# A change to a kernel

A Trainium2 kernel in raw Bass. Each change is traced through the code before it is run; then its result is given, and at the end why.

## The inputs

From the reference program:

~~~python
D_MODEL = 1024
BATCH = 1
SEQ = 256
DEPTH = 2
HEAD_DIM = 64
N_HEADS_SB = 8
N_HEADS_MOBA = 8
W_SB = N_HEADS_SB * HEAD_DIM
W_MOBA = N_HEADS_MOBA * HEAD_DIM
N_BRANCH = 2
IN_COLS = 3 * W_SB + 3 * W_MOBA + N_BRANCH * D_MODEL
SB_Q_BLOCK = 128
MOBA_BLOCK = 256
MOBA_TOPK = 3
MOBA_Q_CHUNK = 16
REL_BUCKETS = 32
REL_MAX_DIST = 128
D_FF = 3584
N_EXPERTS = 8
TOP_K = 2
D_FF_EXPERT = 3584
N_DENSE = (DEPTH + 1) // 2
N_MOE = DEPTH // 2
N_MOD = 6
EPS = 1e-6
NEG_INF = -1e30
kernel_name = 'hybrid_stickbreak_moba_moe_block'
_drawn_inputs = setup_inputs
def setup_inputs(seed: int = 0) -> dict:
    key = jax.random.key(seed)
    ks = jax.random.split(key, 20)
    f32 = jnp.float32
    def w(k, shape, fan_in, mult=1.0):
        return jax.random.normal(k, shape, f32) * (mult * fan_in ** -0.5)
    def gain(k, shape):
        return 1.0 + 0.05 * jax.random.normal(k, shape, f32)
    return {
        'x': jax.random.normal(ks[0], (BATCH, SEQ, D_MODEL), f32),
        'c': jax.random.normal(ks[1], (BATCH, D_MODEL), f32),
        'w_mod': w(ks[2], (DEPTH, D_MODEL, N_MOD * D_MODEL), D_MODEL, 0.5),
        'b_mod': 0.01 * jax.random.normal(ks[3], (DEPTH, N_MOD * D_MODEL), f32),
        'g_mix_pre': gain(ks[4], (DEPTH, D_MODEL)),
        'g_mix_post': gain(ks[5], (DEPTH, D_MODEL)),
        'g_ffn_pre': gain(ks[6], (DEPTH, D_MODEL)),
        'g_ffn_post': gain(ks[7], (DEPTH, D_MODEL)),
        'w_in': w(ks[8], (DEPTH, D_MODEL, IN_COLS), D_MODEL),
        'w_proj_sb': w(ks[9], (DEPTH, W_SB, D_MODEL), W_SB),
        'w_proj_moba': w(ks[10], (DEPTH, W_MOBA, D_MODEL), W_MOBA),
        'w_out': w(ks[11], (DEPTH, D_MODEL, D_MODEL), D_MODEL),
        'rel_bias': 0.5 * jax.random.normal(ks[12], (REL_BUCKETS, N_HEADS_MOBA), f32),
        'w1_dense': w(ks[13], (N_DENSE, D_MODEL, D_FF), D_MODEL),
        'w3_dense': w(ks[14], (N_DENSE, D_MODEL, D_FF), D_MODEL),
        'w2_dense': w(ks[15], (N_DENSE, D_FF, D_MODEL), D_FF),
        'w_router': w(ks[16], (N_MOE, D_MODEL, N_EXPERTS), D_MODEL),
        'w1_moe': w(ks[17], (N_MOE, N_EXPERTS, D_MODEL, D_FF_EXPERT), D_MODEL),
        'w3_moe': w(ks[18], (N_MOE, N_EXPERTS, D_MODEL, D_FF_EXPERT), D_MODEL),
        'w2_moe': w(ks[19], (N_MOE, N_EXPERTS, D_FF_EXPERT, D_MODEL), D_FF_EXPERT),
    }
def setup_inputs(seed=0):
    import zlib
    import numpy as np
    out = dict(_drawn_inputs(seed))
    spreads = {}
    factors = {}
    for name, (base, spread) in spreads.items():
        noise = np.random.default_rng([zlib.crc32(name.encode()), seed]).standard_normal(out[name].shape)
        drawn = base * np.exp(spread * noise) if base else spread * noise
        out[name] = __import__('jax').numpy.asarray(drawn.astype(out[name].dtype))
    for name, factor in factors.items():
        out[name] = (out[name] * factor).astype(out[name].dtype)
    return out
~~~

## The kernel

This version passes the check below. Parts that the changes do not touch are left out, as marked.

~~~python
from contextlib import ExitStack
import concourse.bass as bass
from concourse import mybir
F32 = mybir.dt.float32
F32R = mybir.dt.float32r
I32 = mybir.dt.int32
ALU = mybir.AluOpType
ACT = mybir.ActivationFunctionType
AX = mybir.AxisListType.X
P = 128
D = 1024
KC = D // P
S = 256
C = S // P
DH = 64
HEADS = 8
DEPTH = 2
NB = 512
UNIT = 2048
FF = 3584
FBLK = FF // NB
# ... lines 22 to 25 left out
BLK = 10
MIX_UNITS = 28
FFN_UNITS = 6 * FBLK
RAW = 6
SPLIT = 3
LEAD = 2
MODS = 48
FIRST = 8
# ... lines 34 to 36 left out
DIST = S + P - 1
MIX0 = 0
FFN0 = MIX0 + MIX_UNITS
# ... lines 40 to 45 stand in the diff
def _ring():
    mods = iter(range(MOD_UNITS))
    order = []
    for k in range(FIRST):
        order += [("mod", next(mods)), ("unit", k)]
# ... lines 51 to 57 stand in the diff
    return order
MOD_COLUMNS = _mod_columns()
RING = _ring()
# ... lines 61 to 65 left out
def build(nc, x_d, c_d, mod_units, b_mod, g_rows, pre_units,
          rel_bias, w_router, moe_units, onehot_d, dist_scratch, xn_rows, out_d):
    with ExitStack() as ctx:
        def sb(name, shape, dt=F32):
            return ctx.enter_context(nc.sbuf_tensor(name, shape, dt))
        def sem(name):
            return ctx.enter_context(nc.semaphore(name))
        raw = sb("raw", [P, RAW, UNIT])
        whi = sb("whi", [P, SPLIT, UNIT], F32R)
        wlo = sb("wlo", [P, SPLIT, UNIT], F32R)
        condb = sb("condb", [P, D])
        x = sb("x", [P, C, D])
        hhi = sb("hhi", [P, KC, S], F32R)
        hlo = sb("hlo", [P, KC, S], F32R)
        ohi = sb("ohi", [P, KC, S], F32R)
        olo = sb("olo", [P, KC, S], F32R)
# ... lines 82 to 86 left out
        h32 = vals[:].rearrange("p b c n -> p (b c n)").rearrange("p (k t) -> p k t", k=KC)
# ... lines 88 to 92 left out
        merged = qk[:, 0:C * D].rearrange("p (c n) -> p c n", c=C)
        mtmp = qk[:, 2048:3072].rearrange("p (c n) -> p c n", c=C)
        hid = qk[:, 0:C * NB].rearrange("p (c n) -> p c n", c=C)
        silu = qk[:, C * NB:2 * C * NB].rearrange("p (c n) -> p c n", c=C)
# ... lines 97 to 100 left out
        bias = sb("bias", [P, HEADS, S])
        gate = sb("gate", [P, D])
        eb = sb("eb", [P, 2, 384])
# ... lines 104 to 108 left out
        ones = sb("ones", [P, P])
        iota = sb("iota", [P, P])
        modT = sb("modT", [P, DEPTH * MODS])
        nones = sb("nones", [P, P])
# ... lines 113 to 120 left out
        A = sb("A", [P, KC])
# ... lines 122 to 140 left out
        bank = [ps[:, i, :] for i in range(8)]
# ... lines 142 to 148 left out
        raw_full = [sem(f"raw_full{i}") for i in range(RAW)]
        hi_done = sem("hi_done")
        lo_done = sem("lo_done")
        unit_used = sem("unit_used")
        cond_in = sem("cond_in")
        mod_done = sem("mod_done")
# ... lines 155 to 160 stand in the diff
        cond_ps = sem("cond_ps")
        rel_in = sem("rel_in")
# ... lines 163 to 180 left out
        h32a = sem("h32a")
        h32b = sem("h32b")
        hhi_done = sem("hhi_done")
        hlo_done = sem("hlo_done")
        blk_evac = sem("blk_evac")
# ... lines 186 to 201 left out
        mg_evac = sem("mg_evac")
# ... lines 203 to 211 left out
        silu_done = sem("silu_done")
        g_done = sem("g_done")
# ... lines 214 to 218 left out
        yadd_done = sem("yadd_done")
# ... lines 220 to 245 left out
        def place(s):
            return RING_POS[("unit", s)] if s < MOE0 else s + MOD_UNITS
        def dma_value(s, r):
            return 16 * (place(s) // RAW + 1) + r * 16
        def slot(s):
# ... lines 251 to 274 stand in the diff
            for n, m in enumerate(MOD_COLUMNS[i]):
                tile = raw[:, pos % RAW, n * D:(n + 1) * D]
                nc.vector.scalar_tensor_tensor(tile, tile, 1.0, condb[:], ALU.mult, ALU.mult,
                                               accum_out=modT[:, m:m + 1]).then_inc(mod_done, 1)
        def stream_lo(dve, s):
            split_lo(dve, s)
            for i in MODS_AFTER[s]:
                mod_columns(dve, i)
        G_PRE = [0, 32, 8, 40]
        G_POST = [16, 48, 24, 56]
        SH = [0, 24, 48, 72]
# ... lines 286 to 290 left out
        AB = [0, 8, 9, 10]
        HI = [0, 8, 12]
# ... lines 293 to 298 stand in the diff
        STEP_AT = [16, 19, 22, 25, 28, 31, 33, 36, 38, 41]
        def y_product(eng, q, i):
            if i < (3 if q == 1 else 2):
                eng.wait_ge(yh_done, [0, 2, 5][q] + i + 1)
            else:
                eng.wait_ge(unit_used, NEXT[q + 1] - 3 + i)
        block = ctx.enter_context(nc.Block())
# ... lines 306 to 312 stand in the diff
                sp.dma_start(x[:, c, :], x_d[0, c * P:(c + 1) * P, :]).then_inc(x_in[c], 16)
# ... lines 314 to 321 stand in the diff
                sp.dma_start(raw[:, pos % RAW, :], src).then_inc(raw_full[pos % RAW], 16)
                if pos == 7:
                    sp.wait_ge(dist_sb, 1)
                    sp.dma_start(dist_scratch[:, 0:DIST], distb[:, 0:DIST]).then_inc(dist_out, 16)
                if pos == 24:
                    sp.dma_start(wr[:], w_router[0].rearrange("(k p) e -> p k e", p=P)).then_inc(wr_in, 16)
                if pos == 11:
                    sp.wait_ge(dist_out, 16)
# ... lines 330 to 365 left out
        def _(act):
            def first_norm():
                act.wait_ge(sq_done, 1)
                act.wait_ge(sq1_done, 1)
                def x_transposed(i):
                    c, half = divmod(i, 2)
                    act.wait_ge(xT_done, i + 1)
                    nc.scalar.activation(h32[:, 4 * half:4 * half + 4, c * P:(c + 1) * P],
                                         bank[i].rearrange("p (k t) -> p k t", k=4), ACT.Copy).then_inc(xT_sb, 1)
# ... lines 375 to 379 left out
                act.wait_ge(xT_sb, 4)
                for k in range(KC):
                    if k:
                        split_hi(act, k)
# ... lines 384 to 389 stand in the diff
                if q == 1:
                    act.wait_ge(yadd_done, 4 * (FBLK - 1) + i + 1)
# ... lines 392 to 399 left out
                nc.scalar.activation(scr, yacc[:, c, cols] if q == 1 else bank[Y_BANK[q][i]], ACT.Square,
                                     scale=1.0 / 32, accum_out=ss[:, i:i + 1]).then_inc(ysq_done, 1)
# ... lines 402 to 407 left out
            def hidden_a(n, c):
# ... lines 409 to 411 left out
                for k in range(4):
                    nc.scalar.activation(h32[:, k, c * P:(c + 1) * P], bank[T_BANK[n][c]][:, k * P:(k + 1) * P],
                                         ACT.Identity, scale=A[:, k:k + 1],
                                         bias=modT[:, SH[n] + k:SH[n] + k + 1]).then_inc(h32a, 1)
            def hidden_hi(n, c, half):
                cs = slice(c * P, (c + 1) * P)
                act.wait_ge(h32b if half else h32a, KC * (n - 1) + 4 * (c + 1))
                ks = slice(4 * half, 4 * half + 4)
# ... lines 420 to 431 stand in the diff
                if n < 3:
                    hidden_hi(n, 0, 0)
                    hidden_hi(n, 0, 1)
# ... lines 435 to 443 stand in the diff
                    hidden_hi(n, 1, 1)
            def mixer(l):
                base = MIX1 if l else MIX0
                def block_out(i):
# ... lines 448 to 450 left out
                    else:
                        act.wait_ge(unit_used, base + (8 if l == 0 and i == 3 else 2 * i + 2))
# ... lines 453 to 459 left out
                    if j in (0, 1, 3, 4):
                        b = [0, 1, None, 2, 3][j]
                        nc.scalar.activation(qk[:, b * D:(b + 1) * D].rearrange("p (i n) -> p i n", i=2), src, ACT.Copy,
                                             scale=DH ** -0.5 if b % 2 == 0 else 1.0).then_inc(blk_evac, 1)
# ... lines 464 to 468 left out
                def after_scores(p):
# ... lines 470 to 479 left out
                    for s in range(2):
# ... lines 481 to 484 left out
                        nc.scalar.activation(eb[:, s, S:384], eb[:, s, S:384], ACT.Exp,
                                             bias=nmx[:, 2 * s + 1:2 * s + 2],
# ... lines 487 to 510 left out
                def sigmoid(i):
                    half, branch = divmod(i, 2)
                    act.wait_ge(blk_evac, BLK * (l + 1))
                    cols = slice(branch * D + half * NB, branch * D + (half + 1) * NB)
                    nc.scalar.activation(gates[:, :, cols], gates[:, :, cols], ACT.Sigmoid).then_inc(sig_done, 1)
                def merged_hi(half):
                    for c in range(C):
                        act.wait_ge(mT_done, 4 * l + 2 * half + c + 1)
                        nc.scalar.activation(hhi[:, 4 * half:4 * half + 4, c * P:(c + 1) * P],
                                             bank[6 + c][:].rearrange("p (k t) -> p k t", k=4),
                                             ACT.Copy).then_inc(mhi_done, 1)
                for u in range(MIX_UNITS - 2):
                    if u == 4:
# ... lines 524 to 530 stand in the diff
                        for i in range(4):
                            block_out(i)
                    elif u < 20 and u % 2 == 1 and (l or u > 8):
# ... lines 534 to 548 left out
            def ffn_silu(n, t, units):
                for c in range(n):
                    act.wait_ge(unit_used, units)
                    wait_at_least(act, g_done, t * n + base_of[n])
                    nc.scalar.activation(silu[:, c, :], bank[c][:], ACT.Silu).then_inc(silu_done, 1)
            def ffn_ghi(n, t, c, out):
                act.wait_ge(gT_done, t * n + (base_of[n] + c + 1))
                nc.scalar.activation(out, bank[6 + c][:].rearrange("p (k t) -> p k t", k=4),
                                     ACT.Copy).then_inc(gh_done, 1)
# ... lines 558 to 565 left out
            nc.scalar.activation(h32[:].rearrange("p k t -> p (k t)")[:, 0:D], x[:, 0, :], ACT.Square,
                                 scale=1.0 / 32, accum_out=ss[:, 0:1]).then_inc(sq_done, 1)
            act.wait_ge(cond_ps, 1)
            nc.scalar.activation(condb[:].rearrange("p (i n) -> p i n", i=2), ps[:, 6:8, :], ACT.Silu)\
                .then_inc(cond_done, 1)
# ... lines 571 to 581 stand in the diff
                ffn_ghi(2, 0, c, dense_hidden(0, c))
            for t in range(1, FBLK):
                for j in range(6):
                    if j == 5:
                        ffn_ghi(2, t, 0, dense_hidden(t, 0))
                    split_hi(act, FFN0 + 4 + 6 * (t - 1) + j + LEAD)
# ... lines 588 to 600 left out
            def tokens(item, half):
                act.wait_ge(gath_done, item * 2 + (half + 1))
                for k in range(4 * half, 4 * half + 4):
                    src = bank[2 + half][:, (k % 4) * P:(k % 4 + 1) * P]
                    nc.scalar.activation(h32e[:, k, :], src, ACT.Identity, scale=A[:, k:k + 1],
                                         bias=modT[:, SH[3] + k:SH[3] + k + 1]).then_inc(h32e_done, 1)
# ... lines 607 to 619 left out
            def item(n, p=None):
# ... lines 621 to 630 left out
                for b in range(1 if p is None else 0, FBLK):
                    s0 = BLOCK0 + 6 * b
# ... lines 633 to 658 left out
        def _(dve):
            links = [0]
            def link(ins):
                links[0] += 1
                ins.then_inc(dve_link, 1)
                dve.wait_ge(dve_link, links[0])
            def normed(n, c):
                dve.wait_ge(rstd_done, C * n + c + 1)
                nc.vector.tensor_scalar(xn[:, c, :], x[:, c, :], rstd[:, c:c + 1], None, ALU.mult).then_inc(xn_done, 1)
            def first_norm():
                dve.wait_ge(cond_done, 1)
                mod_columns(dve, 0)
                for k in range(KC):
                    dve.wait_ge(mod_done, 2 * k + 2)
                    cols = slice(SH[0] + k, SC[0] + k + 1, KC)
                    link(nc.vector.tensor_tensor(modT[:, cols], modT[:, cols], colsM[:, cols], ALU.add))
                    nc.vector.scalar_tensor_tensor(A[:, k:k + 1], modT[:, SC[0] + k:SC[0] + k + 1], 1.0,
                                                   colsB[:, G_PRE[0] + k:G_PRE[0] + k + 1], ALU.add, ALU.mult)\
                        .then_inc(ab_done, 1)
# ... lines 678 to 687 stand in the diff
                    if k == 0:
                        dve.wait_ge(dist_ps, 1)
                        nc.vector.tensor_copy(distb[:, 0:DIST], bank[5][0:HEADS, 0:DIST]).then_inc(dist_sb, 1)
                    if k + 1 < KC:
# ... lines 692 to 714 left out
            def gated_y(q, i):
# ... lines 716 to 722 left out
                nc.vector.tensor_tensor(merged[:, c, cols], yacc[:, c, cols] if q == 1 else bank[Y_BANK[q][i]],
                                        gate[:, cols], ALU.mult).then_inc(yg_done, 1)
            def residual(q, c):
                dve.wait_ge(yg_done, 4 * q + 2 * c + 2)
                dve.wait_ge(ry_done, C * q + c + 1)
                nc.vector.scalar_tensor_tensor(x[:, c, :], merged[:, c, :], rstd[:, 4 + c:5 + c], x[:, c, :],
                                               ALU.mult, ALU.add).then_inc(x_done, 1)
            def last_add(i):
                c, half = divmod(i, 2)
                cols = slice(half * NB, (half + 1) * NB)
                y_product(dve, 1, i)
                dve.wait_ge(yadd_done, 4 * (FBLK - 1) + i)
                nc.vector.tensor_tensor(yacc[:, c, cols], yacc[:, c, cols], bank[Y_BANK[1][i]], ALU.add)\
# ... lines 736 to 741 stand in the diff
                    last_add(1)
# ... lines 743 to 751 stand in the diff
                if n < 3:
                    hidden_lo(n, 0, 0)
                    hidden_lo(n, 0, 1)
                if q == 1:
# ... lines 756 to 771 stand in the diff
                    hidden_lo(n, 1, 0)
                    hidden_lo(n, 1, 1)
            def gate_diag(q):
                dve.wait_ge(mod_done, 2 * GT_UNITS[q])
                link(nc.vector.tensor_tensor(gcol[:], modT[:, GT[q]:GT[q] + KC], colsM[:, GT[q]:GT[q] + KC], ALU.add))
                link(nc.vector.tensor_tensor(gcol[:], gcol[:], colsB[:, G_POST[q]:G_POST[q] + KC], ALU.mult))
# ... lines 778 to 780 left out
            def gate_take(q, half):
                dve.wait_ge(gps_done, 2 * q + half + 1)
                src = bank[7] if q == 1 else bank[GATE_BANK[q] + half]
                nc.vector.tensor_copy(gate[:, half * NB:(half + 1) * NB], src).then_inc(gate_sb, 1)
            def mixer(l):
# ... lines 786 to 831 left out
                        after_scores(a)
                def merge_first(half):
# ... lines 834 to 846 stand in the diff
                        nc.vector.tensor_tensor(merged[:, c, cols], merged[:, c, cols], mtmp[:, c, :], ALU.add)\
                            .then_inc(mg_evac, 1)
                def merged_lo(half):
                    for c in range(C):
                        dve.wait_ge(mhi_done, 4 * l + 2 * half + c + 1)
                        nc.vector.tensor_tensor(hlo[:, 4 * half:4 * half + 4, c * P:(c + 1) * P],
                                                bank[6 + c][:].rearrange("p (k t) -> p k t", k=4),
                                                hhi[:, 4 * half:4 * half + 4, c * P:(c + 1) * P].bitcast(F32),
                                                ALU.subtract).then_inc(mlo_done, 1)
# ... lines 856 to 862 stand in the diff
                    if u in (20, 22):
                        merge_first((u - 20) // 2)
                    if u == 23:
# ... lines 866 to 872 stand in the diff
                            gate_take(q, half)
            def ffn_g(n, t, units):
                for c in range(n):
                    dve.wait_ge(unit_used, units)
                    dve.wait_ge(silu_done, t * n + (base_of[n] + c + 1))
                    wait_at_least(dve, gT_done, t * n + base_of[n])
                    nc.vector.tensor_tensor(hid[:, c, :], silu[:, c, :], bank[(2 if n == 2 else 1) + c][:], ALU.mult)\
                        .then_inc(g_done, 1)
            def ffn_glo(n, t, c, hi, lo):
                dve.wait_ge(gh_done, t * n + (base_of[n] + c + 1))
                nc.vector.tensor_tensor(lo, bank[6 + c][:].rearrange("p (k t) -> p k t", k=4), hi.bitcast(F32),
                                        ALU.subtract).then_inc(gl_done, 1)
# ... lines 885 to 899 left out
            nc.vector.memset(nones[:], -1.0).then_inc(const, 1)
# ... lines 901 to 905 left out
            nc.vector.scalar_tensor_tensor(h32[:].rearrange("p k t -> p (k t)")[:, D:2 * D], x[:, 1, :], 1.0 / D, x[:, 1, :],
                                           ALU.mult, ALU.mult, accum_out=ss[:, 1:2]).then_inc(sq1_done, 1)
# ... lines 908 to 912 left out
            nc.vector.tensor_copy(colsB[:], bank[4][:, P:P + 64]).then_inc(cols_sb, 1)
# ... lines 914 to 924 stand in the diff
                s0 = FFN0 + 4 + 6 * t
                for j in range(6):
                    stream_lo(dve, s0 + j + LEAD)
# ... lines 928 to 1019 left out
            def item(n, p=None):
# ... lines 1021 to 1028 left out
                for b in range(1 if p is None else 0, FBLK):
                    s0 = BLOCK0 + 6 * b
# ... lines 1031 to 1086 left out
        def _(pool):
            links = [0]
            def link(ins):
                links[0] += 1
                ins.then_inc(pool_link, 1)
                pool.wait_ge(pool_link, links[0])
# ... lines 1093 to 1214 left out
        def _(pe):
            def three(out, a_hi, a_lo, b_hi, b_lo, first, last, check=True):
                kw = {} if check else {"skip_group_check": True}
                nc.tensor.matmul(out, a_hi, b_hi, start=first, stop=False, **kw)
# ... lines 1219 to 1231 stand in the diff
                for half in range(2):
                    for k in range(4):
                        kk = 4 * half + k
                        ins = nc.tensor.transpose(bank[first + half][:, k * P:(k + 1) * P],
                                                  xn[:, c, kk * P:(kk + 1) * P], ident[:])
                    ins.then_inc(xT_done, 1)
            def rows_half(s, a_hi, a_lo, kcs, out, first, last, c, between=None):
                w_hi, w_lo = unit(s, NB)
                cs = slice(c * P, (c + 1) * P)
                for k in range(4):
                    if c == 0 and k == 2:
                        rest(s)
                    if k == 2 and between is not None:
                        between()
# ... lines 1246 to 1267 stand in the diff
                    nc.tensor.matmul(bank[GATE_BANK[q] + half][:], ones[:], gdiag[:, half * NB:(half + 1) * NB],
                                     start=True, stop=True).then_inc(gps_done, 1)
            def mixer(l):
                base = MIX1 if l else MIX0
                def rows_step(s, a_hi, a_lo, kcs, banks, first, last, between=None):
                    w_hi, w_lo = unit(s, NB)
                    for c in range(C):
                        cs = slice(c * P, (c + 1) * P)
                        for k in range(4):
                            if c == 0 and k == 2:
                                rest(s)
                            ins = three(bank[banks[c]][:], a_hi[:, kcs + k, cs], a_lo[:, kcs + k, cs], w_hi[:, k, :],
                                        w_lo[:, k, :], first and k == 0, last and k == 3)
                        if c == 0 and between is not None:
                            between()
                    return ins
# ... lines 1284 to 1363 left out
                def attention(pos):
# ... lines 1365 to 1371 left out
                    if a < 8:
# ... lines 1373 to 1379 stand in the diff
                    use(s)
                    if u < FIRST and l == 0:
                        pe.wait_ge(hlo_done, u + 1)
                        if u == 0:
                            pe.wait_ge(xT_sb, 4)
                            pe.wait_ge(cols_sb, 2)
                            pe.wait_ge(cond_done, 1)
                        first_blocks(u).then_inc(unit_used, 1)
                    elif u < 20:
                        i, kh = divmod(u, 2)
                        j = ORDER[l][i]
                        if l:
                            b2 = 2 * ((i + 1) % 2)
                            if kh == 0:
                                pe.wait_ge(blk_evac, BLK * l + i - 1)
                        else:
                            b2 = 2 * (i % 2)
                            if kh == 0:
                                pe.wait_ge(blk_evac, i - 3 if i < 6 else i - 1)
                        if j in (0, 1, 3, 4):
                            ins = columns_step(s, kh, b2, between)
                        else:
                            ins = rows_step(s, hhi, hlo, 4 * kh, (b2, b2 + 1), kh == 0, kh == 1, between)
                        ins.then_inc(unit_used, 1)
# ... lines 1404 to 1417 stand in the diff
                        rows_step(s, hhi, hlo, 0, (2, 3), True, False).then_inc(unit_used, 1)
                    attention(2 * u + 1)
                    if u in (22, 24):
                        half = (u - 22) // 2
                        for c in range(C):
                            pe.wait_ge(mg_evac, 8 * l + 4 * half + 3 + c)
# ... lines 1424 to 1432 left out
                for c in range(C):
                    for u in range(MIX_UNITS - 3, MIX_UNITS):
# ... lines 1435 to 1442 left out
                        def between():
                            transposes(2 * l + 1, 0)
# ... lines 1445 to 1450 left out
            def up(n, s, r, kh, banks):
                use(s, r)
                w_hi, w_lo = unit(s, NB)
                for c in range(n):
                    cs = slice(c * P, (c + 1) * P)
                    for k in range(4):
                        if c == 0 and k == 2:
                            rest(s, r)
                        ins = three(bank[banks + c][:], hhi[:, 4 * kh + k, cs], hlo[:, 4 * kh + k, cs], w_hi[:, k, :],
                                    w_lo[:, k, :], kh == 0 and k == 0, kh == 1 and k == 3)
                ins.then_inc(unit_used, 1)
# ... lines 1462 to 1493 left out
            def dense_end():
                t = FBLK - 2
                s0 = MIX1 - 4
# ... lines 1497 to 1531 left out
            def expert_down(s, r, part, b, first=False, last=False):
# ... lines 1533 to 1543 left out
                ins.then_inc(unit_used, 1)
# ... lines 1545 to 1551 left out
            for half in range(2):
                ins = nc.tensor.matmul(bank[6 + half], ones[0:1, :], gate[0:1, half * NB:(half + 1) * NB], start=True,
                                       stop=True)
            ins.then_inc(cond_ps, 1)
            for c in range(C):
                transposes(0, c)
# ... lines 1558 to 1565 stand in the diff
                s0 = FFN0 + 4 + 6 * t
                for j in range(6):
                    if j == 0:
                        pe.wait_ge(silu_done, t * 2 + 2)
                        pe.wait_ge(yadd_done, t * 4 + 2)
                    if j == 2:
                        pe.wait_ge(g_done, t * 2 + 2)
                    if j < 4:
                        up(2, s0 + j, 0, j % 2, 2 * (j // 2))
                    if j == 4 and t < FBLK - 2:
                        if t == 3:
                            pe.wait_ge(gate_sb, 4)
                        dense_down(t, s0 + 4, 0, t)
                    if t == 3 and j in (0, 2):
                        pe.wait_ge(gd_done, KC * 2)
                        if j:
                            pe.wait_ge(gate_sb, 3)
# ... lines 1583 to 1600 stand in the diff
            b5 = bank[5]
            nc.tensor.matmul(b5[:, 0:E], upper[:], mem[:, 0, :], start=True, stop=True)
            nc.tensor.matmul(b5[:, E:2 * E], ones[:], mem[:, 0, :], start=True, stop=False)
            nc.tensor.matmul(b5[:, E:2 * E], upper[:], mem[:, 1, :], start=False, stop=True).then_inc(pos_done, 1)
            nc.tensor.matmul(bank[1][:, 0:E], ones[:], mem[:, 0, :], start=True, stop=False)
            nc.tensor.matmul(bank[1][:, 0:E], ones[:], mem[:, 1, :], start=False, stop=True).then_inc(pos_done, 1)
# ... lines 1607 to 1648 left out
            def item(n, p=None):
                r = n * FBLK
                for b in range(FBLK):
                    t = n * FBLK + b
                    apart = p is None and b == 0
                    s0 = MOE0 if apart else BLOCK0 + 6 * b
# ... lines 1655 to 1725 left out
def _mixer_units(layer, w_in, w_psb, w_pmo, w_out):
# ... lines 1727 to 1730 left out
    else:
        halves = _tiles(w_in[:, UNIT:], 512, NB).transpose(1, 0, 2, 3).reshape(-1, P, UNIT)
# ... lines 1733 to 1778 left out
~~~

## The check

Each version is built for the chip and then run in the instruction-level simulator with its race detector on. The run must end, and the outputs must be finite and agree with the reference within bounds. A version can fail by a data race, a semaphore race, a deadlock, NaN or inf, wrong values, a read of memory that it has not written, or a refusal by the build. The simulator fills memory that was never written with NaN and refuses most reads of bytes that still belong to an earlier tile. The race detector takes semaphore waits and drains, with what follows from them, as order. Queue order serves between TensorE's matmuls and transposes, except in the row-tile case below; on another engine it does not order a compute instruction's write after an earlier compute instruction's read, whatever the distance. It also counts as data races, when nothing orders them, two engines on one PSUM bank and 32-partition quadrant, reads included; two matmuls from different row tiles of one tiling mode into one bank and quadrant; and two Pool instructions in which different Q7 cores both read or both write the same 16 partitions, the cores being counted from each operand's start partition. A wait on an engine's compute instruction covers its earlier compute instructions. Most reads of SBUF or PSUM bytes last written under another tensor's name are refused, padding included.

## Change 1, to the kernel above

~~~diff
--- before.py
+++ after.py
@@ -40,6 +40,7 @@
 MIX1 = FFN0 + FFN_UNITS
 MOE0 = MIX1 + MIX_UNITS
 FFN_BASE = [0, 2 * FBLK]
+WHOLE = (FFN0, MIX1)
 def _mod_columns():
     natural = [(2 * i, 2 * i + 1) for i in range(MOD_UNITS)]
     return [(k, KC + k) for k in range(KC)] + natural[8:36] + natural[44:48] + natural[36:44]
@@ -51,7 +52,7 @@
     for s in range(FIRST, MOE0):
         order.append(("unit", s))
         f = s - FFN0
-        if (s in (8, 9, 10, 11, 12, 13, 15, 17, 18, 20, 21, 23)
+        if (s in (8, 9, 10, 11, 12, 13, 15, 17, 19, 20, 21, 23)
                 or 6 <= f < 40 and f % 2 == 0 or MIX1 + 2 < s <= MIX1 + 13):
             order.append(("mod", next(mods)))
     assert next(mods, None) is None
@@ -155,6 +156,8 @@
         sq1_done = sem("sq1_done")
         xT_sb = sem("xT_sb")
         first_ps = sem("first_ps")
+        first_up = sem("first_up")
+        eb_done = sem("eb_done")
         cnt_sb = sem("cnt_sb")
         small_in = sem("small_in")
         x_in = [sem(f"x_in{c}") for c in range(C)]
@@ -251,24 +254,30 @@
             return place(s) % RAW
         def number(s, r):
             return s + r * 6
+        def splits(s, r=0):
+            return number(s, r) - sum(w < s for w in WHOLE)
+        def home(s):
+            return splits(s) % SPLIT
+        def freed(s, r=0):
+            return number(s, r) - SPLIT + (0 if any(s - SPLIT <= w < s for w in WHOLE) else 1)
         def wait_at_least(eng, semaphore, value):
             if not isinstance(value, int) or value > 0:
                 eng.wait_ge(semaphore, value)
         def split_hi(act, s, r=0, halves=(0, 1)):
             if 0 in halves:
                 act.wait_ge(raw_full[slot(s)], dma_value(s, r))
-                wait_at_least(act, unit_used, number(s, r) - SPLIT + 1)
+                wait_at_least(act, unit_used, freed(s, r))
             for h in halves:
                 part = slice(h * D, (h + 1) * D)
-                nc.scalar.activation(whi[:, s % SPLIT, part], raw[:, slot(s), part], ACT.Copy).then_inc(hi_done, 1)
+                nc.scalar.activation(whi[:, home(s), part], raw[:, slot(s), part], ACT.Copy).then_inc(hi_done, 1)
         def split_lo(dve, s, r=0, halves=(0, 1)):
             if 0 in halves:
-                wait_at_least(dve, unit_used, number(s, r) - SPLIT + 1)
+                wait_at_least(dve, unit_used, freed(s, r))
             for h in halves:
                 part = slice(h * D, (h + 1) * D)
-                dve.wait_ge(hi_done, number(s, r) * 2 + (h + 1))
-                nc.vector.tensor_tensor(wlo[:, s % SPLIT, part], raw[:, slot(s), part],
-                                        whi[:, s % SPLIT, part].bitcast(F32), ALU.subtract).then_inc(lo_done, 1)
+                dve.wait_ge(hi_done, splits(s, r) * 2 + (h + 1))
+                nc.vector.tensor_tensor(wlo[:, home(s), part], raw[:, slot(s), part],
+                                        whi[:, home(s), part].bitcast(F32), ALU.subtract).then_inc(lo_done, 1)
         def mod_columns(dve, i):
             pos = RING_POS[("mod", i)]
             dve.wait_ge(raw_full[pos % RAW], 16 * (pos // RAW + 1))
@@ -293,6 +302,7 @@
         NEXT = [None, FFN0, MIX1, MOE0]
         BLOCK0 = MOE0 - 2
         T_BANK = [None, (6, 4), (6, 4), (6, 0)]
+        MERGE_BANK = [(0, 2, 4, 0), (2, 0, 4, 2)]
         Y_BANK = [(2, 4, 3, 5), (4, 5, 0, 1), (2, 4, 3, 5)]
         ORDER = [list(range(BLK)), [2, 6, 0, 1, 3, 4, 5, 7, 8, 9]]
         NEED = [[3, 4, 4, 4, 5, 5, 5, 5], [4, 4, 4, 4, 6, 6, 6, 6]]
@@ -306,7 +316,7 @@
         @block.sync
         def _(sp):
             def load(s, r, src):
-                sp.wait_ge(lo_done, number(s, r) * 2 - (2 * RAW - 2))
+                sp.wait_ge(lo_done, splits(s, r) * 2 - (2 * RAW - 2))
                 sp.dma_start(raw[:, slot(s), :], src).then_inc(raw_full[slot(s)], 16)
             sp.dma_start(gate[0:1, :], c_d).then_inc(cond_in, 16)
             for c in range(C):
@@ -314,8 +324,10 @@
             for pos, (kind, n) in enumerate(RING):
                 if pos >= RAW:
                     was, m = RING[pos - RAW]
-                    if was == "unit":
-                        sp.wait_ge(lo_done, 2 * m + 2)
+                    if was == "unit" and m in WHOLE:
+                        sp.wait_ge(unit_used, m + 1)
+                    elif was == "unit":
+                        sp.wait_ge(lo_done, 2 * splits(m) + 2)
                     else:
                         sp.wait_ge(mod_done, 2 * m + 2)
                 src = pre_units[n] if kind == "unit" else mod_units[n]
@@ -384,6 +396,10 @@
                     act.wait_ge(ab_done, k + 1)
                     nc.scalar.activation(hhi[:, k, :], h32[:, k, :], ACT.Identity, scale=A[:, k:k + 1],
                                          bias=modT[:, k:k + 1]).then_inc(hhi_done, 1)
+                    if k > 1:
+                        act.wait_ge(hlo_done, k - 1)
+                    nc.scalar.activation(eb[:, k % 2, 0:S], h32[:, k, :], ACT.Identity, scale=A[:, k:k + 1],
+                                         bias=modT[:, k:k + 1]).then_inc(eb_done, 1)
             def square_y(q, i):
                 c, half = divmod(i, 2)
                 cols = slice(half * NB, (half + 1) * NB)
@@ -420,12 +436,13 @@
                 nc.scalar.activation(hhi[:, ks, cs], h32[:, ks, cs], ACT.Copy).then_inc(hhi_done, 1)
             def transition(q):
                 n = q + 1
+                s0 = NEXT[n] + (n < 3)
                 square_y(q, 0)
                 square_y(q, 1)
-                split_hi(act, NEXT[n], halves=(0,))
+                split_hi(act, s0, halves=(0,))
                 square_x(n, 0)
-                split_hi(act, NEXT[n], halves=(1,))
-                split_hi(act, NEXT[n] + 1, halves=(0,))
+                split_hi(act, s0, halves=(1,))
+                split_hi(act, s0 + 1, halves=(0,))
                 if q != 1:
                     square_y(q, 2)
                 hidden_a(n, 0)
@@ -435,9 +452,12 @@
                 if q == 1:
                     square_y(q, 2)
                 square_y(q, 3)
-                split_hi(act, NEXT[n] + 1, halves=(1,))
-                split_hi(act, NEXT[n] + 2)
+                split_hi(act, s0 + 1, halves=(1,))
+                if n == 3:
+                    split_hi(act, s0 + 2)
                 square_x(n, 1)
+                if n < 3:
+                    split_hi(act, s0 + 2)
                 hidden_a(n, 1)
                 if n < 3:
                     hidden_hi(n, 1, 0)
@@ -524,7 +544,7 @@
                         nc.scalar.preload_act_table_set("natural_log_exp_and_others")
                     if u == 25:
                         merged_hi(1)
-                    if l and u or u >= FIRST - LEAD:
+                    if u > 1 if l else u >= FIRST - LEAD:
                         split_hi(act, base + u + LEAD)
                     attention(2 * u)
                     if l == 0 and u == 7:
@@ -571,11 +591,14 @@
             first_norm()
             mixer(0)
             transition(0)
-            for j in range(4):
-                if j:
-                    split_hi(act, FFN0 + j + LEAD)
-                if j == 1:
-                    ffn_silu(2, 0, FFN0 + 2)
+            for c in range(C):
+                if c:
+                    act.wait_ge(unit_used, FFN0 + 2)
+                else:
+                    act.wait_ge(first_up, 1)
+                nc.scalar.activation(silu[:, c, :], bank[c][:], ACT.Silu).then_inc(silu_done, 1)
+            for j in range(2, 4):
+                split_hi(act, FFN0 + j + LEAD)
             def dense_hidden(b, c):
                 return ohi[:, hidden_half(b), c * P:(c + 1) * P]
             for c in range(C):
@@ -678,10 +701,8 @@
                     dve.wait_ge(ab_done, k + 1)
                     if k == 0:
                         split_lo(dve, 0, halves=(0,))
-                    dve.wait_ge(xT_sb, 4)
-                    link(nc.vector.tensor_scalar(eb[:, k % 2, 0:S], h32[:, k, :], A[:, k:k + 1],
-                                                 modT[:, SH[0] + k:SH[0] + k + 1], ALU.mult, ALU.add))
                     dve.wait_ge(hhi_done, k + 1)
+                    dve.wait_ge(eb_done, k + 1)
                     nc.vector.tensor_tensor(hlo[:, k, :], eb[:, k % 2, 0:S], hhi[:, k, :].bitcast(F32), ALU.subtract)\
                         .then_inc(hlo_done, 1)
                     split_lo(dve, k, halves=(0, 1) if k else (1,))
@@ -736,6 +757,7 @@
                     .then_inc(yadd_done, 1)
             def transition(q):
                 n = q + 1
+                s0 = NEXT[n] + (n < 3)
                 coefficients(n)
                 if q == 1:
                     last_add(0)
@@ -743,9 +765,9 @@
                 gated_y(q, 0)
                 gated_y(q, 1)
                 residual(q, 0)
-                split_lo(dve, NEXT[n], halves=(0,))
+                split_lo(dve, s0, halves=(0,))
                 normed(n, 0)
-                split_lo(dve, NEXT[n], halves=(1,))
+                split_lo(dve, s0, halves=(1,))
                 hidden_b(n, 0)
                 if q != 1:
                     gated_y(q, 2)
@@ -756,16 +778,16 @@
                     last_add(2)
                     last_add(3)
                 if n < 3:
-                    split_lo(dve, NEXT[n] + 1, halves=(0,))
+                    split_lo(dve, s0 + 1, halves=(0,))
                 if q == 1:
                     gated_y(q, 2)
                 gated_y(q, 3)
                 residual(q, 1)
                 if n == 3:
-                    split_lo(dve, NEXT[n] + 1, halves=(0,))
-                split_lo(dve, NEXT[n] + 1, halves=(1,))
+                    split_lo(dve, s0 + 1, halves=(0,))
+                split_lo(dve, s0 + 1, halves=(1,))
                 if n < 3:
-                    split_lo(dve, NEXT[n] + 2)
+                    split_lo(dve, s0 + 2)
                 normed(n, 1)
                 hidden_b(n, 1)
                 if n < 3:
@@ -834,13 +856,13 @@
                     for c in range(C):
                         dve.wait_ge(sig_done, 4 * l + 2 * half + 1)
                         dve.wait_ge(unit_used, base + 21 + 2 * half)
-                        nc.vector.tensor_tensor(merged[:, c, half * NB:(half + 1) * NB], bank[4 * half + c][:],
+                        nc.vector.tensor_tensor(merged[:, c, half * NB:(half + 1) * NB], bank[MERGE_BANK[l][2 * half] + c][:],
                                                 gates[:, c, half * NB:(half + 1) * NB], ALU.mult).then_inc(mg_evac, 1)
                 def merge_second(half):
                     for c in range(C):
                         dve.wait_ge(sig_done, 4 * l + 2 * half + 2)
                         dve.wait_ge(unit_used, base + 22 + 2 * half)
-                        link(nc.vector.tensor_tensor(mtmp[:, c, :], bank[(0 if half else 2) + c][:],
+                        link(nc.vector.tensor_tensor(mtmp[:, c, :], bank[MERGE_BANK[l][2 * half + 1] + c][:],
                                                      gates[:, c, D + half * NB:D + (half + 1) * NB], ALU.mult))
                         dve.wait_ge(mg_evac, 8 * l + 4 * half + c + 1)
                         cols = slice(half * NB, (half + 1) * NB)
@@ -856,7 +878,7 @@
                 for u in range(MIX_UNITS - 2):
                     if u == 25:
                         merged_lo(1)
-                    if l and u or u >= FIRST - LEAD:
+                    if u > 1 if l else u >= FIRST - LEAD:
                         stream_lo(dve, base + u + LEAD)
                     attention(2 * u)
                     attention(2 * u + 1)
@@ -866,7 +888,7 @@
                         merged_lo(0)
                     if u in (21, 23):
                         merge_second((u - 21) // 2)
-                    if u == 22:
+                    if u == 23:
                         gate_diag(q)
                     if u == 25:
                         for half in range(2):
@@ -914,11 +936,14 @@
             first_norm()
             mixer(0)
             transition(0)
-            for j in range(4):
-                if j:
-                    stream_lo(dve, FFN0 + j + LEAD)
-                if j == 3:
-                    ffn_g(2, 0, FFN0 + 4)
+            for c in range(C):
+                if c:
+                    dve.wait_ge(unit_used, FFN0 + 4)
+                else:
+                    dve.wait_ge(first_up, 2)
+                dve.wait_ge(silu_done, c + 1)
+                nc.vector.tensor_tensor(hid[:, c, :], silu[:, c, :], bank[2 + c][:], ALU.mult).then_inc(g_done, 1)
+                stream_lo(dve, FFN0 + 2 + c + LEAD)
             for c in range(C):
                 ffn_glo(2, 0, c, *dense_hidden(0, c))
             for t in range(FBLK - 1):
@@ -1219,13 +1244,13 @@
                 nc.tensor.matmul(out, a_lo, b_hi, start=False, stop=False, **kw)
                 return nc.tensor.matmul(out, a_hi, b_lo, start=False, stop=last, **kw)
             def unit(s, n):
-                hi = whi[:, s % SPLIT, :].rearrange("p (k n) -> p k n", n=n)
-                lo = wlo[:, s % SPLIT, :].rearrange("p (k n) -> p k n", n=n)
+                hi = whi[:, home(s), :].rearrange("p (k n) -> p k n", n=n)
+                lo = wlo[:, home(s), :].rearrange("p (k n) -> p k n", n=n)
                 return hi, lo
             def use(s, r=0):
-                pe.wait_ge(lo_done, number(s, r) * 2 + 1)
+                pe.wait_ge(lo_done, splits(s, r) * 2 + 1)
             def rest(s, r=0):
-                pe.wait_ge(lo_done, number(s, r) * 2 + 2)
+                pe.wait_ge(lo_done, splits(s, r) * 2 + 2)
             def transposes(n, c):
                 pe.wait_ge(xn_done, C * n + c + 1)
                 first = T_BANK[n][c] if n else 2 * c
@@ -1246,22 +1271,36 @@
                     ins = three(out, a_hi[:, kcs + k, cs], a_lo[:, kcs + k, cs], w_hi[:, k, :], w_lo[:, k, :],
                                 first and k == 0, last and k == 3)
                 return ins
+            def whole_half(n, c, out):
+                s0 = NEXT[n]
+                if c == 0:
+                    pe.wait_ge(raw_full[slot(s0)], dma_value(s0, 0))
+                for k in range(4):
+                    pe.wait_ge(h32a, KC * (n - 1) + 4 * c + k + 1)
+                    ins = nc.tensor.matmul(out, h32[:, k, c * P:(c + 1) * P], raw[:, slot(s0), k * NB:(k + 1) * NB],
+                                           start=k == 0, stop=False)
+                return ins
             def phase_start(n, banks, added=0):
                 s0 = NEXT[n]
                 for c in range(C):
-                    for j in range(3):
-                        if c == 0:
-                            use(s0 + j)
-                            if j == 2:
-                                wait_at_least(pe, yadd_done, added)
-                        if j < 2:
-                            pe.wait_ge(hlo_done, HI[n] + 2 * c + j + 1)
-                        def between():
-                            transposes(n, 1)
-                        ins = rows_half(s0 + j, hhi, hlo, 4 * (j % 2), bank[banks[j] + c], j != 1, j == 1, c,
-                                        between if (c, j) == (0, 2) else None)
+                    for j in range(4):
+                        if j == 0:
+                            ins = whole_half(n, c, bank[banks[0] + c])
+                        else:
+                            if c == 0:
+                                use(s0 + j)
+                                if j == 2:
+                                    wait_at_least(pe, yadd_done, added)
+                            if j < 3:
+                                pe.wait_ge(hlo_done, HI[n] + 2 * c + (2 if j == 1 else 1))
+                            def between():
+                                transposes(n, 1)
+                            ins = rows_half(s0 + j, hhi, hlo, 4 * (j % 2), bank[banks[j] + c], j == 2, j % 2 == 1, c,
+                                            between if (c, j) == (0, 3) else None)
                         if c:
                             ins.then_inc(unit_used, 1)
+                        elif n == 1 and j % 2:
+                            ins.then_inc(first_up, 1)
             def gate_rows(q):
                 pe.wait_ge(gd_done, KC * (q + 1))
                 for half in range(2):
@@ -1373,7 +1412,7 @@
                         pe.wait_ge(blk_evac, BLK * l + NEED[l][a])
                         wait_at_least(pe, olo_done, 8 * l + a - 1 if a >= 2 else 0)
                         scores(a)
-                for u in range(3 if l else 0, MIX_UNITS - 3):
+                for u in range(4 if l else 0, MIX_UNITS - 3):
                     s = base + u
                     def between():
                         attention(2 * u)
@@ -1404,14 +1443,15 @@
                     elif u < 24:
                         half, branch = divmod(u - 20, 2)
                         if u == 20:
-                            pe.wait_ge(blk_evac, BLK * (l + 1))
+                            pe.wait_ge(blk_evac, BLK * l + 9)
                             pe.wait_ge(olo_done, 8 * l + 4)
                         if u == 21:
+                            pe.wait_ge(blk_evac, BLK * (l + 1))
                             pe.wait_ge(olo_done, 8 * l + 8)
                         if u == 23:
                             pe.wait_ge(mg_evac, 8 * l + 2)
-                        banks = [(0, 1), (2, 3), (4, 5), (0, 1)][u - 20]
-                        rows_step(s, ohi, olo, 4 * branch, banks, True, True, between).then_inc(unit_used, 1)
+                        b0 = MERGE_BANK[l][u - 20]
+                        rows_step(s, ohi, olo, 4 * branch, (b0, b0 + 1), True, True, between).then_inc(unit_used, 1)
                     else:
                         pe.wait_ge(mlo_done, 4 * l + 2)
                         pe.wait_ge(mg_evac, 8 * l + 4)
@@ -1558,8 +1598,7 @@
             pe.wait_ge(rel_in, 32)
             nc.tensor.matmul(bank[5][0:HEADS, 0:DIST], relx, onehot, start=True, stop=True).then_inc(dist_ps, 1)
             mixer(0)
-            phase_start(1, (0, 0, 2))
-            up(2, FFN0 + 3, 0, 1, 2)
+            phase_start(1, (0, 0, 2, 2))
             for c in range(C):
                 hidden_T(2, 0, c)
             for t in range(FBLK - 1):
@@ -1583,18 +1622,23 @@
                         nc.tensor.matmul(bank[7], ones[:], gdiag[:, j // 2 * NB:(j // 2 + 1) * NB], start=True,
                                          stop=True).then_inc(gps_done, 1)
             dense_end()
-            phase_start(2, (2, 2, 0), 4 * FBLK)
+            phase_start(2, (2, 2, 0, 0), 4 * FBLK)
             mixer(1)
             pe.wait_ge(gate_sb, 6)
             pe.wait_ge(wr_in, 16)
+            def keep_busy(count):
+                for i in range(count):
+                    nc.tensor.matmul(bank[2][:, 0:P], ones[:], nones[:], start=True, stop=True)
             for c in range(C):
                 if c:
+                    keep_busy(20)
                     transposes(3, c)
                 for k in range(KC):
                     pe.wait_ge(h32b if k >= 4 else h32a, KC * 2 + 4 * c + k % 4 + 1)
                     ins = nc.tensor.matmul(bank[4][:, c * E:(c + 1) * E], h32[:, k, c * P:(c + 1) * P], wr[:, k, :],
                                            start=k == 0, stop=k == KC - 1)
             ins.then_inc(lg_done, 1)
+            keep_busy(9)
             pe.wait_ge(tokid_set, 1)
             pe.wait_ge(mem_done, 1)
             mem = rt[:, 7, :, :]
~~~

### Trace

1. Hunks in order.
- `WHOLE = (FFN0, MIX1)`: units 28 and 70 (FFN0 = 28, MIX1 = 28+42).
- `_ring`: an early mod moves from after unit 18 to after unit 19.
- New semaphores `first_up`, `eb_done`.
- `splits`, `home`, `freed` replace the indices into `whi`/`wlo`, the `hi_done`/`lo_done` values and the `unit_used` values that the splits wait for.
- `MERGE_BANK`: PSUM banks for merge units u = 20..23, per layer.
- SP `load` and ring waits: `splits`, plus `unit_used` for whole units.
- ACT `first_norm`: writes `eb`, formerly DVE's work.
- ACT transition: starts at `s0 = NEXT[n] + 1` for n < 3; mixer splits start at u = 2 for l = 1; silu waits are split by c.
- DVE: the same shifts; merges read `MERGE_BANK`; `gate_diag` at u = 23; hid is split by c.
- PE: `home`, `splits`, `whole_half`, a four-unit `phase_start`, mixer l = 1 from u = 4, merge banks and waits, `keep_busy`.

2. Split indices. splits(28)=28 is never split; splits(29)=28, home 1; splits(31)=30, home 0; splits(32)=31, home 1. Does `freed` name the previous tenant? For s=29 index 28 follows index 25, unit 25: 26 uses needed, freed = 26. For s=31 index 27 is unit 27: 28 needed, freed = 28. For s=32 index 28 is unit 29: 30 needed, freed = 32-3+1 = 30. For r > 0 the addend 6r leaves home unchanged mod 3. In `load`, 2·splits-10 is the low part of the split six earlier. These agree.

3. Whole unit in `raw`. PE waits `raw_full[slot(s0)]` and `h32a` at KC*(n-1)+4c+k+1; ACT's `hidden_a` gives four per c, so n=1 sees 1..4 then 5..8. The operands are fp32 `h32` and fp32 `raw`. SP reuses the slot after `unit_used >= m+1`, which comes from the j=0, c=1 matmul, after all readings. The next units 29..33 sit in other slots, so no cycle arises. `vals` is rewritten in layer 1 after `unit_used` base+2, later than that read.

4. `phase_start` groups. j=0 starts and leaves open, j=1 adds k 4..7 and stops; j=2 starts, j=3 stops. Banks for n=1: 0,1 and 2,3. `hlo_done` at j=1 is HI+2c+2, covering both halves. `first_up` is 1 after bank 0 and 2 after bank 2; ACT silu c=0 waits 1, DVE waits 2; c=1 waits FFN0+2 and FFN0+4. These close.

5. `eb` in `first_norm`. ACT at k=2 waits `hlo_done >= 1`, so DVE's read at k=0 is finished before `eb[:,0]` is rewritten; at k=7 it waits 6. DVE waits `eb_done >= k+1` before reading. The removed `xT_sb` wait guarded a DVE read of `h32` that no longer exists.

6. Split coverage. Layer 0 FFN: transition takes 29, 30, 31, then 32 and 33, then the t loop from 34. Layer 1: transition takes 71, 72, 73, and u=2 takes 74. Unit 73 now passes through `split_lo`, not `stream_lo`, while the ring still puts a mod after it (`MIX1 + 2 < s`). Are that mod's columns still computed? The definition of `MODS_AFTER` is left out. If it maps each unit to the mods directly after it, mod 37 is skipped, mod_done ends at 94, and a ring wait for 96 would stall. This stays a suspicion resting on an unseen line.

7. Merge banks, start of layer 1. Block i=9 goes to b2 = 2*((9+1)%2) = 0, banks 0,1; u=20 writes banks 2,3 and waits blk_evac 10+9, block 8's evacuation. u=21 writes banks 0,1 after blk_evac 20. Layer 0: block 9 is in 2,3; u=20 writes 0,1, u=21 writes 2,3. Both are ordered.

8. Merge banks, end. Layer 1: u=22 writes 4,5 and u=23 writes `MERGE_BANK[1][3]` = 2, banks 2,3, after mg_evac >= 8l+2, which releases u=20's results. The next unit, u=24, runs the `else` branch: waits `mlo_done >= 4*l+2` and `mg_evac >= 8*l+4`, then `rows_step(s, hhi, hlo, 0, (2, 3), True, False)`. It overwrites banks 2 and 3. Who must have read them first? `merge_second(1)`, which reads `bank[MERGE_BANK[1][3] + c]` = banks 2,3 after unit_used base+24.

9. Is u=24 held until that read ends? mg_evac counts: merge_first(0) gives 8l+1..2, merge_second(0) 8l+3..4, merge_first(1) 8l+5..6, merge_second(1) 8l+7..8. The wait for 8l+4 = 12 is met by half 0. mlo_done 4l+2 comes from `merged_lo(0)`, which DVE issues at u=23 ahead of `merge_second(1)`. `use(s)` needs unit base+24's low split, which DVE makes at u=22; `rest(s)` likewise. The 8l+7 wait for half 1's transposes sits after unit 24's matmuls. No wait puts the DVE read before the PE write.

10. Timing of that pair. u=23's last matmul raises unit_used to base+24, releasing DVE's reads, and PE goes straight on to unit 24 in the same banks, all four quadrants, with start=True on bank 2. The Trainium skill, PSUM page, says TensorE writing and VectorE reading one bank and quadrant together collide, and that the reads return wrong data. In layer 0, `MERGE_BANK[0][3]` is 0, so merge_second(1) reads banks 0,1 and the same u=24 waits suffice; only layer 1's table breaks it.

11. Remaining edits. `keep_busy` writes bank 2 before and after the router; the last residual's reads of Y_BANK[2] precede x_done, on which `xn` for c=1 depends, but the first `keep_busy(20)` stands ahead of that transposes wait. Its guards would be earlier waits such as gate_sb 6 and the h32b waits for c=0. DVE issues gated_y(2,2), reading bank 3, after hidden_b(3,0); gated_y(2,0) on bank 2 precedes residual(2,0). Bank 2 is therefore free on DVE, and ACT's square of it feeds the same residual. `ones` and `nones` are set at the start.

12. Weighing. The layer 1 collision on banks 2,3 between unit 24's matmuls and `merge_second(1)` follows from printed lines and is unordered on every schedule. The possible missing mod depends on an omitted definition; the skipped DMA's slot would also be rewritten with no wait on its completion, so the stall would come later. The forecast is a data race on PSUM banks 2 and 3 in the second mixer.

Verdict before the run: it fails with a data race (chance of passing: 4 in 100).

### Result

The version deadlocked.

~~~text
DeadlockException: Deadlock detected!
simulate(): machine quiescent with 8 timeline(s) still parked — deadlock:
  The program has branches, so an instruction said to be still to come may never run.
  Core 0: SP is stuck at I-329 (DMACopy, kernel.py:334): mod_done (Sem110) is 94 and must be >= 96. Everything found on this core that adds to it has run; DVE I-3950 (TensorScalarPtr, kernel.py:286) is the last in program order.
  Core 0: PL is stuck at I-6158 (EventSemaphore, just before kernel.py:1139): ysq_done (Sem168) is 8 and must be >= 10. ACT I-1797 (Activation, kernel.py:416) would add 1, but comes 52 instructions after I-1717, where ACT is stuck; 5 more instructions would add to it.
  Core 0: DVE is stuck at I-4066 (TensorTensor, kernel.py:279): hi_done (Sem106) is 174 and must be >= 175. ACT I-1718 (Activation, kernel.py:272) would add 1, but comes 1 instruction after I-1717, where ACT is stuck; 269 more instructions would add to it.
  Core 0: ACT is stuck at I-1717 (EventSemaphore, just before kernel.py:272): raw_full5 (Sem105) is 352 and must be >= 368. SP I-329 (DMACopy, kernel.py:334) would add 16, but SP is stuck at it; 7 more instructions would add to it.
  Core 0: PE is stuck at I-9684 (EventSemaphore, just before kernel.py:1370): olo_done (Sem159) is 13 and must be >= 14. DVE I-4070 (TensorTensor, kernel.py:843) would add 1, but comes 2 instructions after I-4066, where DVE is stuck; 2 more instructions would add to it.
~~~

## Trying a fix

Step 6 found it: `split_lo` on unit 73 skips mod 37's two columns, so `mod_done` stops at 94 and SP waits for 96. The repair supplies them through `stream_lo`. It also mends the still-hidden clash of steps 8 to 10: `MERGE_BANK[1][3]` returns to 0.

~~~diff
--- before.py
+++ after.py
@@ -303,5 +303,5 @@
         BLOCK0 = MOE0 - 2
         T_BANK = [None, (6, 4), (6, 4), (6, 0)]
-        MERGE_BANK = [(0, 2, 4, 0), (2, 0, 4, 2)]
+        MERGE_BANK = [(0, 2, 4, 0), (2, 0, 4, 0)]
         Y_BANK = [(2, 4, 3, 5), (4, 5, 0, 1), (2, 4, 3, 5)]
         ORDER = [list(range(BLK)), [2, 6, 0, 1, 3, 4, 5, 7, 8, 9]]
@@ -788,5 +788,5 @@
                 split_lo(dve, s0 + 1, halves=(1,))
                 if n < 3:
-                    split_lo(dve, s0 + 2)
+                    stream_lo(dve, s0 + 2)
                 normed(n, 1)
                 hidden_b(n, 1)
~~~

Mod 37's load waits only for unit 68's split, which precedes the transition, so `mod_done` can reach 96. After u=22, PE waits for `mg_evac` up to 8l+4 before its transposes; banks 0 and 1 are therefore free for u=23, and u=24 no longer meets `merge_second(1)`. Everything after the old stall, `keep_busy` and the expert split indices included, is still unrun; that is the main risk. Chance of passing: 80 in 100.

The patched version passed the check.

The run confirms the two edits together as a cure; neither edit was tried alone, and the patched version was not run on a chip. The `stream_lo` edit rests on the left-out `MODS_AFTER`. The forecast's "only" is false: SP must first pass earlier ring waits, as at unit 72, whose `sp.wait_ge(mod_done, 2 * m + 2)` is for mod 36. Given up: DVE computes mod 37 before `normed(n, 1)`.

## Why change 1 failed

A semaphore wait needs as many increments as it counts; the rule follows from the code. Before the change, layer 1's loop met unit 73 at u = 1 through `stream_lo`, which also calls `mod_columns`. Banks 2 and 3 were safe because u = 23 wrote banks 0 and 1. A chip would hang too (not run): the Trainium skill, on debugging hangs, lists unsatisfiable semaphore waits as a cause.

The trace in hindsight. Step 6 found the fault and its number but left it as a suspicion. Step 12 then ranked it last with "so the stall would come later", an order never counted. The stuck load is unit 89 = MIX1 + 19, split at u = 17 by `base + u + LEAD`, while the bank collision needs u = 23 and 24. The deadlock comes first.

The remark that the skipped DMA's slot is rewritten without a wait on its completion gives no reason for a later stall, and the message reports no such race. Step 11 also misplaces a read: `residual` reads `merged`, and DVE's reads of `Y_BANK[2]` stand in `gated_y`.

Steps 8 to 10 describe a second hazard, which no run reached because the machine stopped earlier. The patched version lacks it: u = 23 is back on banks 0 and 1. Its own wait for 8l + 2 does not cover u = 21's results there, but after u = 22 PE has already passed `pe.wait_ge(mg_evac, 8 * l + 4 * half + 3 + c)` up to 12, after half 0's last read of those banks.

To carry over. When a prologue takes over one more unit from a streaming loop, check what else the loop did for that unit, here `mod_columns`, and count the increments against every wait on them. Place each fault found by its loop trip before ranking which is met first.
